# A change to a kernel

A Trainium2 kernel in raw Bass. Each change is traced through the code before it is run; then its result is given, and at the end why.

## The inputs

From the reference program:

~~~python
D_MODEL = 1024
BATCH = 1
SEQ = 512
DEPTH = 2
GRID_W = 64
CTX_LEN = 256
HEAD_DIM = 64
N_HEADS_A = 8
N_KV_A = 2
N_HEADS_B = 8
N_KV_B = 2
BRANCH_WIDTH = 512
CONV_K = 3
WINDOW = 128
Q_BLOCK = 128
N_BRANCH = 3
N_EXPERTS = 16
EXPERT_HIDDEN = 1024
CAPACITY_FACTOR = 2
ROPE_BASE = 10000.0
EPS = 1e-6
NEG_INF = -1e30
KV_A = N_KV_A * HEAD_DIM
KV_B = N_KV_B * HEAD_DIM
KV_END = 2 * KV_A + 2 * KV_B
OFF_QA = KV_END
OFF_QB = OFF_QA + N_HEADS_A * HEAD_DIM
OFF_CONV = OFF_QB + N_HEADS_B * HEAD_DIM
OFF_GATE = OFF_CONV + 3 * BRANCH_WIDTH
PROJ_WIDTH = OFF_GATE + N_BRANCH * D_MODEL
DEPTH_2 = 1
A_HEADS = D_MODEL // (2 * HEAD_DIM)
A_KV_HEADS = max(1, A_HEADS // 4)
A_WINDOW = 128
B_HEADS = D_MODEL // (2 * HEAD_DIM)
B_PATTERNS = ((128, 1), (512, 4), (2048, 16))
BLOCK = 128
ROPE_THETA = 10000.0
NEG = -1e30
A_WIDTH = A_HEADS * HEAD_DIM
A_KV_WIDTH = A_KV_HEADS * HEAD_DIM
B_WIDTH = B_HEADS * HEAD_DIM
MIX_WIDTH = A_WIDTH + B_WIDTH
IN_WIDTH = sum(IN_SPLITS)
def setup_inputs(seed=0):
    out = dict(first_inputs(seed))
    for name, value in second_inputs(seed + 1).items():
        if name != "x":
            out[name + "_2"] = value
    return out
def setup_inputs(seed=0):
    import zlib
    import numpy as np
    out = dict(_drawn_inputs(seed))
    spreads = {}
    factors = {'ctx': 3.119,
     'g_mix': 4.549,
     'g_ffn': 5.887,
     'qg_a': 8.0,
     'kg_a': 8.0,
     'qg_b': 8.0,
     'kg_b': 8.0,
     'sink_b': 8.0,
     'norm_gain_2': 2.706,
     'q_norm_a_2': 8.0,
     'k_norm_a_2': 8.0,
     'sinks_a_2': 8.0,
     'q_norm_b_2': 8.0,
     'k_norm_b_2': 8.0}
    for name, (base, spread) in spreads.items():
        noise = np.random.default_rng([zlib.crc32(name.encode()), seed]).standard_normal(out[name].shape)
        drawn = base * np.exp(spread * noise) if base else spread * noise
        out[name] = __import__('jax').numpy.asarray(drawn.astype(out[name].dtype))
    for name, factor in factors.items():
        out[name] = (out[name] * factor).astype(out[name].dtype)
    return out
~~~

## The kernel

This version passes the check below. Parts that the changes do not touch are left out, as marked.

~~~python
from contextlib import ExitStack
import numpy as np
import concourse.bass as bass
from concourse import mybir
F32 = mybir.dt.float32
ALU = mybir.AluOpType
ACT = mybir.ActivationFunctionType
AX = mybir.AxisListType
P = 128
D = 1024
KD = D // P
NX, NC = 512, 256
# ... lines 13 to 28 left out
PB_ADA, PG_MIX, PG_FFN, PCONV, PQK, PEXTRA = 0, 48, 56, 64, 76, 80
SH1, SC1, GT1, SH2, SC2, GT2 = (8 * j for j in range(6))
C_ID, C_PICK, C_ROT, C_HEAD, C_MASK, C_IOTA = 0, 128, 136, 264, 392, 392 + 7 * P
# ... lines 32 to 75 left out
        self.sem, self.at = sem, {k: n + 1 for n, k in enumerate(keys)}
        assert len(self.at) == len(keys)
def program(nc, x, c, ctx_in, c_ctx, w_ada, b_ada, g_mix, g_ffn, w_in, qg_a, kg_a, qg_b, kg_b, sink_b, conv_w,
            w_branch, w_out, w_router, w_e_gate, w_e_up, w_e_down, norm_gain_2, w_in_2, q_norm_a_2, k_norm_a_2,
            sinks_a_2, q_norm_b_2, k_norm_b_2, w_out_2, consts, out):
    with ExitStack() as stack:
        def sb(name, shape):
            return stack.enter_context(nc.sbuf_tensor(name, shape, F32))
        def sem(name):
            return stack.enter_context(nc.semaphore(name))
        ps = stack.enter_context(nc.psum_tensor("ps", [P, 8 * 512], F32))
# ... lines 87 to 118 left out
        idx = stack.enter_context(nc.sbuf_tensor("idx", [P, 12], mybir.dt.uint32))
# ... lines 120 to 124 left out
        ident = con[:, C_ID:C_ID + P]
# ... lines 126 to 148 left out
        mod3 = mod[:].rearrange("p l (k w) -> p l k w", w=2)
# ... lines 150 to 162 left out
        gathered = [[vbuf[:, 0:D], vbuf[:, D:2 * D], merged[:, 0:D]], [merged[:, 0:D], merged[:, D:2 * D]]]
# ... lines 164 to 181 left out
        xs_pair = [hT[:, n * 2 * KD * P:(n + 1) * 2 * KD * P].rearrange("p (k s) -> p k s", k=KD) for n in range(2)]
# ... lines 183 to 315 left out
        def with_modulation(l, jobs):
# ... lines 317 to 334 left out
            return order + [k for _, k in due]
# ... lines 336 to 382 left out
        STREAMS = [(0, "x"), (0, "c"), (1, "x")]
# ... lines 384 to 388 left out
        def event(name, keys):
            return Count(sem(name), keys)
# ... lines 391 to 396 left out
        acc_ready = event("squares_added", STREAMS)
        square_added = event("square_added", list(range(1, KD - 1)))
        lgT_ready = event("logits_copied", STREAMS)
        rtok_ready = event("token_scale_ready", STREAMS)
# ... lines 401 to 418 left out
        p_ready = event("exp_ready", [j + (a,) for j in of("E") for a in range(2)])
        sd_ready = event("sink_shifted", of("K"))
        sx_ready = event("sink_exp_ready", of("K"))
        rc_ready = event("row_sum_inverted", of("Q"))
        bank_jobs = [of("T", "R")[r::2] for r in range(2)]
        bank_of = {j: r for r in range(2) for j in bank_jobs[r]}
        tb_full = [event(f"turned_full{r}", bank_jobs[r]) for r in range(2)]
        tb_done = [event(f"turned_copied{r}", bank_jobs[r]) for r in range(2)]
        pv_done = event("values_summed", of("V"))
        oT_ready = event("outT_ready", of("O"))
        sig_ready = event("gate_sigmoid", of("gate", "silg"))
        gate_used = event("gate_used", of("branch", "silg"))
        ada_copied = event("modulation_copied", [j for j in of("adf") if j[3] == 3] + of("rsum"))
        ada_done = event("modulation_ready", of("adft", "adag"))
        acc_used = event("modulation_chunk_used", of("acc"))
        sil_sig = sem("cond_sigmoid")
        sil_ready = sem("cond_ready")
        aff_max, aff_exp = event("router_max", STREAMS), event("router_exp", STREAMS)
        aff_ready = event("router_softmax", STREAMS)
        picked, chosen_ready = event("tokens_picked", STREAMS), event("chosen_ready", STREAMS)
        tok_ready = event("tok_ready", of("tok"))
        TILES_OF = {"x": (0, NX // P), "c": (NX // P, NT // P)}
        SPAN = {"x": (0, NX), "c": (NX, NT)}
        rows_written = {(l, st): sem(f"rows_written{l}{st}") for l, st in STREAMS}
        rows_landed = {(l, st): sem(f"rows_landed{l}{st}") for l, st in STREAMS}
        xt_ready, out_added = event("x_in_token_order", of("xt")), event("out_added", of("wt"))
        ROUNDS = E // QUAD
        job = {}
        used, parts = [0] * 5, [0] * 5
        turn = [0]
        SIDE_BANK = [3072, 3584]
        HALF_ORDER = [("eg", 0), ("eu", 0), ("eg", 1), ("eu", 1), ("ed", 0), ("ed", 1)]
        def first_pieces(i):
            at = {}
            def put(u, *pieces):
                at.setdefault(u, []).extend(pieces)
            if i > 0:
                outs = [("out", i - 1, d) for d in range(KD)] + [("outc", i - 1, n) for n in range(4)]
                for n, p in enumerate(outs):
                    put(1 + n // 2, p)
            for k in range(4):
                put(9 + k, ("ht", i, k))
            if i + 1 < ROUNDS:
                put(16, ("in", i + 1, 0), ("ht", i, 4), ("ht", i, 5))
                put(17, ("ht", i, 6), ("in", i + 1, 1), ("ht", i, 7))
                for d in range(2, KD):
                    put(16 + d, ("in", i + 1, d))
            else:
                put(16, ("ht", i, 4), ("ht", i, 5))
# ... lines 468 to 474 left out
        for u in range(AHEAD):
            for part in range(2):
                FIRST_STEPS.append(("product", 0, "eg", 0, u, part))
# ... lines 478 to 482 left out
        for u in range(AHEAD):
            FIRST_STEPS.append(("product", 0, "eg", 0, u, "c"))
# ... lines 485 to 506 left out
        def first_copied(p):
            return {"in": first_in, "inc": first_in, "ht": first_turned, "out": first_added_out, "outc": first_added_out}[p[0]]
        def first_bank(p):
            return SIDE_BANK[FIRST_PIECES.index(p) % 2]
        def side_pieces(i):
            at = {}
            if i > 0:
                for d in range(KD):
                    at.setdefault(2 * d + 2, []).append(("out", i - 1, d))
            if i + 1 == ROUNDS:
                for d in range(6):
                    at[42 + d] = [("out", i, d, 0)]
            else:
                for d, r in enumerate((20, 22, 24, 26, 28, 30, 34, 38)):
                    at.setdefault(r, []).append(("in", i + 1, d))
            at.setdefault(28, []).append(("ht", i, 0))
            at.setdefault(37, []).append(("ht", i, 1))
            return at
        WEIGHT_ORDER = [("eg", 0), ("eu", 0), ("eg", 1), ("eu", 1), ("ed", 0), ("ed", 1)]
        PAIR_STEPS = []
        PAIR_STEPS += [("piece", ("in", 0, 0))]
        for i in range(ROUNDS):
# ... lines 529 to 534 stand in the diff
        PAIR_STEPS += [("piece", ("out", ROUNDS - 1, d, 0)) for d in (6, 7)]
        PAIR_STEPS += [("piece", ("out", ROUNDS - 1, d, 1)) for d in range(KD)]
        PIECES = [s[1] for s in PAIR_STEPS if s[0] == "piece" and s[1][0] != "ht"]
        pair_used = event("pair_chunk_used", [s[1:] for s in PAIR_STEPS if s[0] == "chunk"])
        piece_full = event("piece_full", PIECES)
        pair_turned = event("pair_hidden_turned", [s[1] for s in PAIR_STEPS if s[0] == "piece" and s[1][0] == "ht"])
        pair_copied = event("pair_hidden_copied", [("ht", i, p) for i in range(ROUNDS) for p in range(2)])
# ... lines 542 to 548 stand in the diff
            x, y = (0, 2048) if i % 2 == 0 else (2048, 0)
# ... lines 550 to 556 stand in the diff
        last_in = [None] * (RING + MORE)
        chunk_prev = []
        in_turn = []
        ring_count = [0]
        second_first = {}
        chunk_at = []
        chunk_end = []
        chunk_key = {}
        def second_place(r):
            if r in ONCE_AT:
                return RING + EARLY + LATE + ONCE_AT.index(r)
            if r == 0:
                in_turn.extend(range(RING, RING + EARLY))
                in_turn.extend((ring_count[0] + k) % RING for k in range(RING))
                in_turn.extend(range(RING + EARLY, RING + EARLY + LATE))
            in_turn.append(in_turn.pop(0))
            return in_turn[-1]
        def add_chunk(key, dmas, s=None):
            n = len(chunks)
            if s is None:
                s = ring_count[0] % RING
                ring_count[0] += 1
# ... lines 579 to 600 left out
        EXPERT_W = {"eg": w_e_gate, "eu": w_e_up, "ed": w_e_down}
# ... lines 602 to 616 left out
        def expert_loads(l, i, r, s):
            if l == 0:
                w, half, kk, pair = ROUND[0][r]
                return [(e, bass.AP(EXPERT_W[w].tensor, i * (D * FH) + ((2 * pair + e) * D + kk * 2 * P) * FH + half * 512,
# ... lines 621 to 623 left out
            if s == GAPS:
                return [(q, bass.AP(EXPERT_W[w].tensor, at + q // 2 * D * FH + q % 2 * 512, [[FH, P], [1, 512]])) for q in range(4)]
            if s in SPLIT:
                line = [[NC, 4], [1, NC]] if s == IN_XT else [[1, FH]]
                return [(e, bass.AP(EXPERT_W[w].tensor, at + e * D * FH, [[FH, P]] + line)) for e in range(2)]
            return [(0, bass.AP(EXPERT_W[w].tensor, at, [[FH, P], [D * FH, 2], [1, FH]]))]
# ... lines 630 to 767 left out
        def _(pe):
# ... lines 769 to 775 left out
            def keep_clock(b, n):
                for _ in range(n):
                    pe.matmul(ps[:, b:b + NX], ident, iota, start=True, stop=True)
# ... lines 779 to 815 left out
            def need(ev, key):
                pe.wait_ge(ev.sem, ev.at[key])
# ... lines 818 to 831 left out
            def run(j):
# ... lines 833 to 852 left out
                elif kind == "xt":
                    t, h = j[2:]
                    b = begin(j, SIDE)
                    for n in range(4):
                        mm = pe.transpose(ps[:, b + n * P:b + (n + 1) * P], xT[:, 4 * h + n, t * P:(t + 1) * P], ident)
# ... lines 858 to 932 left out
                elif kind == "pv":
# ... lines 934 to 936 left out
                    part(pe.transpose(ps[:, b:b + rows], prob[0:rows, l, 0:P], ident[0:rows, 0:rows]), j)
# ... lines 938 to 956 left out
                elif kind == "rb":
                    pe.wait_ge(s_router, 16 * (l + 1))
                    need(ada_done, ("adag", l, SH2 // 8))
                    b = begin(j)
                    for k in range(KD):
                        mm = pe.matmul(ps[0:E, b:b + 2], wr[:, k, :], mod3[:, l, SH2 + k, :], start=k == 0, stop=k == KD - 1)
# ... lines 963 to 989 left out
                elif kind == "lt":
# ... lines 991 to 993 left out
                    for t in range(t0, t1):
                        o = b + (t - t0) * E
                        mm = pe.transpose(ps[:, o:o + E], lgT[:, t * P:(t + 1) * P], ident[0:E, 0:E])
                    part(mm, j)
                elif kind == "tok":
                    t = j[2]
                    b = begin(j)
                    for k in range(KD):
                        mm = pe.transpose(ps[:, b + k * P:b + (k + 1) * P], xT[:, k, t * P:(t + 1) * P], ident)
                    part(mm, j)
                elif kind == "affT":
# ... lines 1005 to 1007 left out
                    for t in range(t0, t1):
                        o = b + (t - t0) * P
                        mm = pe.transpose(ps[0:GROUPS[j[2]] * E, o:o + P], copies[j[2]][:, t - t0].rearrange("p g e -> p (g e)"), ident)
# ... lines 1011 to 1030 left out
                elif kind == "S":
                    u = UNITS[l][j[2]]
                    q, k, _ = attn_bufs(l, u["br"])
# ... lines 1034 to 1043 left out
                elif kind == "T":
# ... lines 1045 to 1048 left out
                    for n, m in enumerate(range(2 * j[3], min(2 * j[3] + 2, len(u["tiles"])))):
                        for a in range(2):
                            o = b + (2 * n + a) * P
                            mm = pe.transpose(ps[:, o:o + P], scored(j[1], j[2], a, u)[:, m * P:(m + 1) * P], ident)
                    mm.then_inc(tb_full[bank_of[j]].sem, 1)
                elif kind == "R":
                    need(rc_ready, ("Q",) + j[1:])
                    b = begin_bank(j)
                    for g in range(4):
                        mm = pe.transpose(ps[:, b + g * P:b + (g + 1) * P], sq[:, g * P:(g + 1) * P], ident)
                    mm.then_inc(tb_full[bank_of[j]].sem, 1)
                elif kind == "V":
# ... lines 1061 to 1067 left out
                    if not late:
                        for r in range(2):
                            last = [t for t in bank_jobs[r] if t[0] == "T" and t[1] == l and t[2] // 2 == h]
                            if last:
                                need(tb_done[r], last[-1])
# ... lines 1073 to 1088 left out
            def experts_first():
                for slot in (HEAD_SUMS, SIDE):
                    pe.wait_ge(free[slot], used[slot])
                def piece(p):
# ... lines 1093 to 1099 left out
                    if kind == "in":
                        pe.wait_ge(rows_landed[0, "x"], 32 * (i + 1))
                        if i > 0:
                            pe.wait_ge(rows_landed[0, "c"], 16 * (i + 1))
                        for g in range(3 if i else 2):
                            mm = pe.transpose(ps[:, b + g * P:b + (g + 1) * P], gathered[0][g][:, n * P:(n + 1) * P], ident)
                    elif kind == "inc":
                        pe.wait_ge(rows_landed[0, "c"], 16)
                        for h in range(2):
                            d = 2 * n + h
                            mm = pe.transpose(ps[:, b + h * P:b + (h + 1) * P], gathered[0][2][:, d * P:(d + 1) * P], ident)
# ... lines 1111 to 1113 left out
                    elif kind == "ht":
                        pe.wait_ge(first_hidden.sem, first_hidden.at[i, n // 4])
                        for g in range(3):
                            mm = pe.transpose(ps[:, b + g * P:b + (g + 1) * P], hid[:, n // 4, g, n % 4 * P:(n % 4 + 1) * P], ident)
# ... lines 1118 to 1129 left out
                def set_clear(i, w, half):
                    if w == "eg" and half == 0 and i > 0:
# ... lines 1132 to 1134 left out
                    elif w == "eg" and half == 1:
# ... lines 1136 to 1140 left out
                for step in FIRST_STEPS:
# ... lines 1142 to 1144 left out
                    _, i, w, half, kk, sub = step
                    if step[1:] == (0, "eg", 0, 0, 0):
# ... lines 1147 to 1154 left out
                    if sub == 0:
                        last = ("ht", i, 2 * kk + 1) if w == "ed" else ("in", i, 2 * kk + 1)
                        need(first_copied(last), last)
# ... lines 1158 to 1179 left out
                for t in range(4):
                    mm = pe.matmul(ps[:, b + 2 * t:b + 2 * t + 2], h3[:, 0, t * P:(t + 1) * P], ones[:, 0:2], start=True, stop=True)
                part(mm, ("nsum", 1))
                b = begin(("norm", 1, "mix", 0))
                keep_clock(b, 1)
                need(factor_ready, 1)
                part(pe.matmul(ps[:, b:b + NX], ones[:, :], sq[:, 0:NX], start=True, stop=True), ("norm", 1, "mix", 0))
                for p in FIRST_PIECES[-2:]:
                    pe.wait_ge(first_added_out.sem, first_added_out.at[p])
            def experts_second():
                keep_clock(pair_bank("eg", 0, 0), 4)
                def piece(p):
                    kind, i, n = p[0:3]
                    if kind == "ht":
                        need(pair_hidden, (i, n))
                        b = pair_bank("ht", n, i)
                        for k in range(KD):
                            mm = pe.transpose(ps[:, b + k * P:b + (k + 1) * P], hid[:, n, k // 4, k % 4 * P:(k % 4 + 1) * P], ident)
                        mm.then_inc(pair_turned.sem, 1)
                        return
                    at = PIECES.index(p)
# ... lines 1201 to 1207 stand in the diff
                    else:
                        pairs = (0, 1) if len(p) == 3 else p[3:4]
                        need(pair_out, (i, pairs[-1]))
                        need(pair_weighted, i)
                        for g in pairs:
                            mm = pe.matmul(ps[:, b:b + NX], ye[:, g, n * P:(n + 1) * P], gTx[:, g, :], start=g == pairs[0], stop=g == pairs[-1])
                    mm.then_inc(piece_full.sem, 1)
                def bank_clear(i, w, pair):
                    if (w, pair) == ("eg", 0) and i > 0:
                        need(pair_in, ("in", i, KD - 1))
                    if (w, pair) in (("eg", 0), ("eu", 0)) and i > 0:
                        if w == "eg":
                            need(pair_copied, ("ht", i - 1, 1))
                        else:
                            need(pair_out, (i - 1, 0))
                    elif (w, pair) == ("eg", 1) and i > 0:
                        need(pair_out, (i - 1, 1))
                    elif (w, pair) == ("eu", 1):
                        need(pair_hidden, (i, 0))
                    elif w == "ed":
                        need(pair_copied, ("ht", i, pair))
                def first_raw(d):
                    if d == 0:
# ... lines 1231 to 1233 left out
                    need(hpre, (2, "mix", d, 0))
                    b = BANK[job[RAW[0]][0]]
                    mm = pe.matmul(ps[:, b:b + NX], ring3(slot)[:, d, 0:P], m3[:, d, 0:NX], start=d == 0, stop=d == KD - 1)
                    if d == KD - 1:
                        part(mm, RAW[0])
                        chunk_end[cn] = (full[job[RAW[0]][0]], job[RAW[0]][2])
                    b = BANK[job["norm", 2, "mix"][0]]
                    need(sq_ready, ("n", 2, "mix", d))
                    mm = pe.matmul(ps[:, b:b + NX], ones[:, :], h3[:, d, 0:NX], start=d == 0, stop=d == KD - 1)
                    if d == KD - 1:
                        part(mm, ("norm", 2, "mix"))
                for step in PAIR_STEPS:
                    if step[0] == "piece":
                        piece(step[1])
                        if step[1][0:2] == ("out", ROUNDS - 1) and step[1][3] and step[1][2] >= 3:
                            first_raw(step[1][2] - 3)
                        continue
                    _, i, w, pair, k = step
                    if k == 0:
                        bank_clear(i, w, pair)
                    b = pair_bank(w, pair, i)
# ... lines 1255 to 1262 stand in the diff
                            s0 = pair * P + e * CX
                            to = ps[e * CX:(e + 1) * CX, b + h * 512:b + (h + 1) * 512]
                            if slot == IN_XT:
                                to = to.rearrange("p (h f) -> p h f", h=2)
                            mm = pe.matmul(to, lhs[:, k, s0:s0 + CX], second_weights(slot, e, h),
                                           start=k == 0, stop=k == KD - 1, tile_position=(0, e * CX))
                    mm.then_inc(pair_used.sem, 1)
                    chunk_end[n] = (pair_used.sem, pair_used.at[step[1:]])
                for d in range(KD - 3, KD):
                    first_raw(d)
            pe.wait_ge(s_ident, 16)
            pe.wait_ge(s_cond, 32)
            b = begin(("cond", 0))
            part(pe.transpose(ps[:, b:b + 2 * KD], cond, ident[0:2 * KD, 0:2 * KD]), ("cond", 0))
            pe.wait_ge(s_x, 32)
            for d in range(KD):
                b = begin(("xT", d))
                for t in range(6):
                    mm = pe.transpose(ps[:, b + t * P:b + (t + 1) * P], tok[:, t, d * P:(d + 1) * P], ident)
                part(mm, ("xT", d))
            run(("pv", 0))
# ... lines 1284 to 1291 left out
            for j in PLAN[2][1:]:
                run(j)
        @block.sync
        def _(sp):
            def load(n):
                slot = chunk_at[n][0]
                if chunk_prev[n] is not None:
                    done, value = chunk_end[chunk_prev[n]]
                    sp.wait_ge(done, value)
                if n - LOOPC[0] in FIRST_PLACES:
                    done, value = chunk_end[LOOPC[0] - 1]
                    sp.wait_ge(done, value)
                elif second_first.get(slot) != n:
                    pass
                elif slot == IN_XT:
                    sp.wait_ge(hpre.sem, hpre.at[1, "mix", KD - 1, NX])
                elif slot == IN_KQ or slot == GAPS:
                    sp.wait_ge(acc_ready.sem, acc_ready.at[1, "x"])
                elif slot == MIDDLE - 1:
                    sp.wait_ge(xw_ready.sem, xw_ready.at["wout", 1, KD - 1, "x"])
                elif slot == MIDDLE:
                    sp.wait_ge(rows_written[1, "x"], 64)
                elif MIDDLE < slot <= SCRATCH:
                    sp.wait_ge(chosen_ready.sem, chosen_ready.at[1, "x"])
                    sp.wait_ge(rows_landed[1, "x"], 32)
                elif slot >= RING:
                    sp.wait_ge(gate_used.sem, gate_used.at["branch", 1, 1, KD - 1])
                for at, src in chunks[n]:
                    if len(at) == 2:
                        dst = expert_dst(at[0], slot, at[1])
                    else:
                        rows, k, ks, cs = at
                        dst = ring3(slot, k)[rows, ks, cs]
                    sp.dma_start(dst, src).then_inc(w_full[slot], 16)
            def write_rows(l, st, a, e):
                for t in range(a, e):
                    r = (t - TILES_OF[st][0]) * P
                    sp.wait_ge(tok_ready.sem, tok_ready.at["tok", l, t])
                    sp.dma_start(rows[l, st][r:r + P, :], token_rows[l][:, t, :]).then_inc(rows_written[l, st], 16)
            sp.dma_start(con[:, 0:C_ROT], consts[:, 0:C_ROT]).then_inc(s_ident, 16)
            sp.dma_start(tok[:, 0:4, :], x[0].rearrange("(t p) d -> p t d", p=P)).then_inc(s_x, 16)
            sp.dma_start(tok[:, 4:6, :], ctx_in[0].rearrange("(t p) d -> p t d", p=P)).then_inc(s_x, 16)
            for n in range(RING + 4):
                load(n)
            sp.dma_start(con[:, C_ROT:C_HELD], consts[:, C_ROT:C_HELD]).then_inc(s_const, 16)
            end = RING + 4
            for n in range(end, LOOPC[0] + 3):
                load(n)
            write_rows(0, "x", 0, 2)
            load(LOOPC[0] + 3)
# ... lines 1342 to 1351 left out
            for r in ONCE_AT[:later] + ONCE_AT[later + 1:]:
                load(LOOPC[1] + r)
            for n in range(LOOPC[1] + EARLY, len(chunks)):
                if second_first.get(MIDDLE - 1) == n:
                    load(LOOPC[1] + ONCE_AT[later])
                if second_first.get(MIDDLE) == n:
                    write_rows(1, "x", 0, 4)
                if n - LOOPC[1] not in ONCE_AT:
                    load(n)
            for j in of("wt"):
                m, t = j[2:]
                sp.wait_ge(out_added.sem, out_added.at[j])
                sp.dma_start(out[0, t * P:(t + 1) * P, m * CH:(m + 1) * CH], xtok[t][:, m, :]).then_inc(s_out, 16)
            sp.wait_ge(s_out, 16 * len(of("wt")))
        @block.gpsimd
        def _(pool):
            phases = [0]
            def meet():
                phases[0] += 1
                pool.sem_inc(s_phase, 1)
                pool.wait_ge(s_phase, 4 * phases[0])
            def fetch_rows(l, i, groups):
                for g in groups:
                    m = 2 * i + g if g < 2 else 8 + i
                    pool.indirect_dma_start(gathered[l][g], None, rows[l, "xxc"[g]],
                                            bass.IndirectOffsetOnAxis(idx[:, m:m + 1], 0)).then_inc(rows_landed[l, "xxc"[g]], 16)
            load_params(pool, 1)
            pool.dma_start(wr[:, :, :], w_router[0].rearrange("(k p) e -> p k e", p=P)).then_inc(s_router, 16)
            for l in range(DEPTH):
                if l == 1:
                    pool.wait_ge(oT_ready.sem, oT_ready.at["O", 1, 2 * TILES[1] - 1])
                    pool.dma_start(con[:, C_COS:C_HELD], consts[:, C_COS2:C_END]).then_inc(s_rope2, 16)
                    pool.dma_start(con[:, C_MASK:C_MASK + 6 * P], consts[:, C_MASK2:C_COS2]).then_inc(s_rope2, 16)
                    meet()
                pool.wait_ge(rows_written[l, "x"], 64)
                pool.wait_ge(chosen_ready.sem, chosen_ready.at[l, "x"])
                fetch_rows(l, 0, (0, 1))
                if l == 0:
                    pool.wait_ge(rows_written[0, "c"], 32)
                    pool.wait_ge(chosen_ready.sem, chosen_ready.at[0, "c"])
                    fetch_rows(0, 0, (2,))
                    pool.wait_ge(first_full.sem, first_full.at["inc", 0, 3])
                    fetch_rows(0, 1, (0, 1, 2))
                    for i in range(2, ROUNDS):
                        pool.wait_ge(first_full.sem, first_full.at["in", i - 1, KD - 1])
                        fetch_rows(0, i, (0, 1, 2))
# ... lines 1398 to 1404 stand in the diff
                self.eng, self.step, self.n, self.phases = eng, step_sem, 0, 0
            def do(self, ins, ev=None, key=None):
                if ev is None:
                    self.n += 1
                    ins.then_inc(self.step, 1)
                    self.eng.wait_ge(self.step, self.n)
                else:
                    ins.then_inc(ev.sem, 1)
                    self.eng.wait_ge(ev.sem, ev.at[key])
            def need(self, ev, key):
                self.eng.wait_ge(ev.sem, ev.at[key])
            def read(self, key):
                slot, _, value = job[key]
                self.eng.wait_ge(full[slot], value)
                return BANK[slot]
            def release(self, key):
                self.eng.sem_inc(free[job[key][0]], 1)
            def meet(self):
                self.phases += 1
                self.eng.sem_inc(s_phase, 1)
                self.eng.wait_ge(s_phase, 4 * self.phases)
        @block.scalar
        def _(act):
            A = Engine(act, act_step)
            sc = nc.scalar
            def func(o, i, f, **kw):
                return sc.activation(o, i, f, **kw)
# ... lines 1432 to 1444 left out
            def root(to, key, w, n):
                b = A.read(key)
                A.do(func(to[:, 0:w], ps[:, b:b + w], ACT.Sqrt, bias=epsn[:, n == D:(n == D) + 1]), rms_ready, key)
                A.release(key)
            def norm(ph, w, parts):
# ... lines 1450 to 1453 left out
                for a, e in parts:
                    for d in range(KD):
                        A.need(hpre, ph + (d, a))
                        A.do(func(h3[:, d, a:e], h3[:, d, a:e], ACT.Identity, bias=mod3[:, l, SH1 + d, a // 512:a // 512 + 1],
                                  scale=amp4[:, l, 0, d, a // 512:a // 512 + 1]), h_ready, ph + (d, a))
            def into_second():
                A.need(amp_ready, (2, 0))
                for d in range(KD):
                    A.need(pair_added, ("out", ROUNDS - 1, d, 1))
                    A.do(func(m3[:, d, 0:NX], xT[:, d, 0:NX], ACT.Identity, bias=zero3[:, d, 0:1], scale=amp4[:, 2, 0, d, 0:1]),
# ... lines 1464 to 1467 left out
            def run(j):
# ... lines 1469 to 1475 left out
                elif kind == "nc":
                    key = ("norm", 1, "mix", NX)
                    b = A.read(key)
                    A.do(func(rs[:, NX:NT], ps[:, b:b + NC], ACT.Sqrt, bias=epsn[:, 1:2]), rms_ready, key)
# ... lines 1480 to 1529 left out
                elif kind == "ss":
# ... lines 1531 to 1537 left out
                    A.do(func(rtok[:, t0:t1], sums, ACT.Sqrt, bias=epsn[:, 1:2]), rms_ready, j)
# ... lines 1539 to 1543 left out
                elif kind == "tok":
# ... lines 1545 to 1547 left out
                    A.do(func(token_rows[l][:, t, :], ps[:, b:b + D], ACT.Identity, scale=rtok[:, t:t + 1]), tok_ready, j)
# ... lines 1549 to 1565 left out
                elif kind == "E":
                    u = UNITS[j[1]][j[2]]
                    for a in range(2):
                        A.need(s_ready, ("S",) + j[1:] + (a,))
                        A.do(func(scored(j[1], j[2], a, u), scored(j[1], j[2], a, u), ACT.Exp, bias=stats(nms, j[2] // 4, u, a), scale=-1.0,
# ... lines 1571 to 1593 left out
            def experts_first():
                def taken(p):
                    act.wait_ge(first_full.sem, first_full.at[p])
                    b = first_bank(p)
                    kind, i, n = p
                    if kind == "in":
                        for w_, (a, e) in enumerate(((0, 2 * P), (2 * P, 3 * P))[0:2 if i else 1]):
                            ins = func(xs3[:, n, a:e], ps[:, b + a:b + e], ACT.Identity, bias=mod3[:, 0, SH2 + n, w_:w_ + 1],
                                       scale=amp4[:, 0, 1, n, w_:w_ + 1])
                            if w_ or i == 0:
                                A.do(ins, first_in, p)
                            else:
                                A.do(ins)
                    elif kind == "inc":
                        for h in range(2):
                            d = 2 * n + h
                            ins = func(xs3[:, d, 2 * P:3 * P], ps[:, b + h * P:b + (h + 1) * P], ACT.Identity,
                                       bias=mod3[:, 0, SH2 + d, 1:2], scale=amp4[:, 0, 1, d, 1:2])
                            if h:
                                A.do(ins, first_in, p)
                            else:
                                A.do(ins)
                    else:
                        A.do(sc.copy(hidT[:, n, :], ps[:, b:b + 3 * P]), first_turned, p)
                def sigmoid(i, half):
                    act.wait_ge(first_used.sem, first_used.at[i, "eg", half, 3])
                    A.do(func(hid[:, half, 0:3, :], ps[:, SET[0]:SET[0] + 3 * 512].rearrange("p (g f) -> p g f", g=3), ACT.Sigmoid),
                         first_sig, (i, half))
                def squares(h, sides):
                    last = ROUNDS - 1
                    for a, e in sides:
                        for d in range(4 * h, 4 * h + 4):
                            p = ("out", last, d) if a == 0 else ("outc", last, d // 2)
# ... lines 1627 to 1632 left out
                for d in range(KD):
                    taken(("in", 0, d))
                for m in range(4):
                    taken(("inc", 0, m))
                for i in range(ROUNDS):
                    sigmoid(i, 0)
                    for k in range(3):
                        taken(("ht", i, k))
                    sigmoid(i, 1)
                    taken(("ht", i, 3))
                    if i + 1 < ROUNDS:
                        for p in (("in", i + 1, 0), ("ht", i, 4), ("ht", i, 5), ("ht", i, 6), ("in", i + 1, 1), ("ht", i, 7),
                                  ("in", i + 1, 2), ("in", i + 1, 3)):
                            taken(p)
                        output(i, 0)
                        for d in range(4, KD):
                            taken(("in", i + 1, d))
                    else:
                        for k in range(4, KD):
                            taken(("ht", i, k))
                        output(i, 0)
                        squares(0, halves(NT))
                    output(i, 1)
                A.do(func(tmpc[:, 0:1], epsn[:, 1:2], ACT.Sqrt))
                squares(1, [(0, NX)])
                b = A.read(("nsum", 1))
                A.do(func(rtok[:, 0:4], ps[:, b:b + 8].rearrange("p (t z) -> p t z", z=2)[:, :, 0], ACT.Sqrt, bias=epsn[:, 1:2]),
                     rms_ready, ("norm", 1, "mix", 0))
                A.release(("nsum", 1))
                squares(1, [(NX, NT)])
            def experts_second():
# ... lines 1664 to 1671 stand in the diff
                    if i > 0:
                        A.need(pair_turned, ("ht", i - 1, pair))
                    b = pair_bank("eg", pair, i)
                    A.do(func(hid[:, pair, 0:2, :], ps[:, b:b + D].rearrange("p (g f) -> p g f", g=2), ACT.Sigmoid), pair_sig, (i, pair))
                def turned(i, pair):
                    A.need(pair_turned, ("ht", i, pair))
                    if i > 0:
                        A.need(pair_used, (i - 1, "ed", pair, KD - 1))
                    b = pair_bank("ht", pair, i)
                    A.do(sc.copy(hid_pair[:, :, pair * P:(pair + 1) * P], ps[:, b:b + D].rearrange("p (k s) -> p k s", k=KD)),
                         pair_copied, ("ht", i, pair))
                def output(i, pair):
                    A.need(pair_used, (i, "ed", pair, KD - 1))
                    if i > 0:
                        A.need(piece_full, ("out", i - 1, KD - 1))
                    b = pair_bank("ed", pair, i)
                    A.do(sc.copy(ye[:, pair, :], ps[:, b:b + D]), pair_out, (i, pair))
                for d in range(KD):
# ... lines 1690 to 1695 stand in the diff
                    sigmoid(i, 1)
                    for p in ins[2:4]:
                        taken(p)
                    for p in ins[4:5]:
                        taken(p)
                    turned(i, 0)
                    for p in ins[5:7]:
                        taken(p)
                    turned(i, 1)
                    for p in ins[7:]:
                        taken(p)
                    output(i, 0)
                    output(i, 1)
            for j in FIRST:
                run(j)
            for l in range(DEPTH):
                norm((l, "mix"), NT, halves(NT)[0:2 - l])
                for j in PLAN[l]:
                    run(j)
                if l == 1:
                    A.meet()
# ... lines 1717 to 1721 left out
        def _(dve):
# ... lines 1723 to 1775 left out
            def modulation_group(j):
                l, g = j[1:]
                b = V.read(j)
                bias = pv[:, l, PB_ADA + 8 * g:PB_ADA + 8 * (g + 1)].rearrange("p (r h) -> p r h", h=2)
                for w in range(2):
                    ins = v.tensor_tensor(mod3[:, l, 8 * g:8 * (g + 1), w].rearrange("p (r h) -> p r h", h=2),
                                          ps[:, b + 8 * w:b + 8 * (w + 1)].rearrange("p (h r) -> p r h", h=2), bias, ALU.add)
# ... lines 1783 to 1787 left out
                for m, (sc_, gain_at) in enumerate(((SC1, PG_MIX), (SC2, PG_FFN))):
                    if 8 * g == sc_:
                        gain = pv[:, l, gain_at:gain_at + KD].unsqueeze(2).broadcast_to([P, KD, 2])
                        V.do(v.scalar_tensor_tensor(amp4[:, l, m], mod3[:, l, sc_:sc_ + KD, :], 1.0, gain, ALU.add, ALU.mult))
                        V.do(v.tensor_scalar(amp4[:, l, m], amp4[:, l, m], D ** 0.5, None, ALU.mult), amp_ready, (l, m))
            def modulation_first(j):
                g = j[2]
                b = V.read(j)
                for h in range(2):
                    bias = pv[:, 0, PB_ADA + 8 * g + h:PB_ADA + 8 * (g + 1):2].unsqueeze(2).broadcast_to([P, 4, 2])
                    ins = v.tensor_tensor(mod3[:, 0, 8 * g + h:8 * (g + 1):2, :],
                                          ps[:, b + 8 * h:b + 8 * (h + 1)].rearrange("p (r w) -> p r w", w=2), bias, ALU.add)
# ... lines 1800 to 1804 left out
                if g == 1:
                    gain = pv[:, 0, PG_MIX:PG_MIX + KD].unsqueeze(2).broadcast_to([P, KD, 2])
                    V.do(v.scalar_tensor_tensor(amp4[:, 0, 0], mod3[:, 0, SC1:SC1 + KD, :], 1.0, gain, ALU.add, ALU.mult))
# ... lines 1808 to 1811 left out
            def run(j):
# ... lines 1813 to 1833 left out
                elif kind == "pv":
                    params(1)
                    V.do(v.tensor_reduce(of_group[:, :], ident.rearrange("p (g e) -> p g e", e=E), AX.X, ALU.add))
                    V.do(v.tensor_reduce(of_expert[:, :], ident.rearrange("p (g e) -> p e g", e=E), AX.X, ALU.add))
# ... lines 1838 to 1907 left out
                elif kind == "rb":
# ... lines 1909 to 1918 left out
                    V.do(v.tensor_scalar(diag[:, 0, :], ident[0:E, 0:E], bcol[:, 0:1], None, ALU.mult))
                    V.do(v.tensor_scalar(diag[:, 1, :], ident[0:E, 0:E], bcol[:, 1:2], None, ALU.mult), diag_ready, j)
# ... lines 1921 to 1938 left out
                elif kind == "wout":
# ... lines 1940 to 1942 left out
                    V.do(v.scalar_tensor_tensor(xT[:, d, a:e], ps[:, b:b + e - a], mod3[:, l, GT1 + d, a // 512:a // 512 + 1],
# ... lines 1944 to 2058 left out
            def choose(l, st, b):
# ... lines 2060 to 2067 left out
                V.do(v.tensor_copy(idx[:, lo:lo + n], chosen[:, 0, lo:lo + n]), chosen_ready, (l, st))
# ... lines 2069 to 2086 left out
            def experts_first():
                def added(p):
# ... lines 2089 to 2091 left out
                    if kind == "out":
                        V.do(v.scalar_tensor_tensor(xT[:, n, 0:NX], ps[:, b:b + NX], mod3[:, 0, GT2 + n, 0:1], xT[:, n, 0:NX],
                                                    ALU.mult, ALU.add), first_added_out, p)
                        return
                    for d in (2 * n, 2 * n + 1):
                        o = b + d % 2 * NC
                        ins = v.scalar_tensor_tensor(xT[:, d, NX:NT], ps[:, o:o + NC], mod3[:, 0, GT2 + d, 1:2], xT[:, d, NX:NT],
# ... lines 2099 to 2103 left out
                def hidden(i, half, w):
                    g = hid[:, half, 0:3, :]
                    at = SET[0 if w == "eg" else 1]
                    banks = ps[:, at:at + 3 * 512].rearrange("p (g f) -> p g f", g=3)
                    if w == "eg":
# ... lines 2109 to 2116 left out
                for i in range(ROUNDS):
# ... lines 2118 to 2122 left out
                    hidden(i, 0, "eg")
# ... lines 2124 to 2127 left out
                    hidden(i, 1, "eg")
                    hidden(i, 1, "eu")
                last = ROUNDS - 1
# ... lines 2131 to 2138 left out
                for p in [("out", last, d) for d in range(4)] + [("outc", last, n) for n in range(2)]:
# ... lines 2140 to 2143 left out
                for d in range(4, KD):
                    added(("out", last, d))
# ... lines 2146 to 2148 left out
                added(("outc", last, 2))
                V.need(rms_ready, ("norm", 1, "mix", 0))
                V.do(v.reciprocal(rtok[:, 0:4], rtok[:, 0:4]))
                V.do(v.tensor_tensor(sq[:, 0:NX].rearrange("p (t f) -> p t f", f=P), ident.unsqueeze(1).broadcast_to([P, 4, P]),
                                     rtok[:, 0:4].unsqueeze(2).broadcast_to([P, 4, P]), ALU.mult), factor_ready, 1)
                added(("outc", last, 3))
# ... lines 2155 to 2160 left out
            def experts_second():
                def added(i, d, *pair):
                    p = ("out", i, d) + pair
                    V.need(piece_full, p)
                    b = SIDE_BANK[PIECES.index(p) % 2]
                    V.do(v.scalar_tensor_tensor(xT[:, d, 0:NX], ps[:, b:b + NX], mod3[:, 1, GT2 + d, 0:1], xT[:, d, 0:NX],
                                                ALU.mult, ALU.add), pair_added, p)
                def hidden(i, pair, w):
                    g = hid[:, pair, 0:2, :]
                    b = pair_bank(w, pair, i)
                    if w == "eg":
# ... lines 2172 to 2175 left out
                    if w == "eg":
# ... lines 2177 to 2179 left out
                for i in range(ROUNDS):
# ... lines 2181 to 2183 left out
                    hidden(i, 0, "eg")
# ... lines 2185 to 2191 left out
                    hidden(i, 1, "eg")
# ... lines 2193 to 2225 left out
~~~

## The check

Each version is built for the chip and then run in the instruction-level simulator with its race detector on. The run must end, and the outputs must be finite and agree with the reference within bounds. A version can fail by a data race, a semaphore race, a deadlock, NaN or inf, wrong values, a read of memory that it has not written, or a refusal by the build. The simulator fills memory that was never written with NaN and refuses most reads of bytes that still belong to an earlier tile.

## Change 1, to the kernel above

~~~diff
--- before.py
+++ after.py
@@ -529,6 +529,7 @@
             pieces_at = side_pieces(i)
             if i == 0:
                 pieces_at.update({d - 1: [("in", 0, d)] for d in range(1, KD)})
+                pieces_at.update({d + 8: [("inb", 0, d)] for d in range(KD)})
             for r in range(len(WEIGHT_ORDER) * KD):
                 PAIR_STEPS += [("piece", p) for p in pieces_at.get(r, [])]
                 PAIR_STEPS.append(("chunk", i) + WEIGHT_ORDER[r // KD] + (r % KD,))
@@ -542,7 +543,7 @@
         pair_sig = event("pair_gate_sigmoid", [(i, p) for i in range(ROUNDS) for p in range(2)])
         pair_hidden = event("pair_hidden", [(i, p) for i in range(ROUNDS) for p in range(2)])
         pair_out = event("pair_out_copied", [(i, p) for i in range(ROUNDS) for p in range(2)])
-        pair_in = event("pair_in_copied", [p for p in PIECES if p[0] == "in"])
+        pair_in = event("pair_in_copied", [p for p in PIECES if p[0] in ("in", "inb")])
         pair_added = event("pair_out_added", [p for p in PIECES if p[0] == "out"])
         pair_weighted = event("pair_gates_placed", list(range(ROUNDS)))
         def pair_bank(w, pair, i):
@@ -550,7 +551,7 @@
             return {("eg", 0): x, ("eu", 0): 1024, ("eg", 1): y, ("eu", 1): x, ("ht", 0): 1024, ("ed", 0): 1024,
                     ("ht", 1): y, ("ed", 1): x}[w, pair]
         def evacuated(p):
-            return {"out": pair_added, "in": pair_in}[p[0]]
+            return {"out": pair_added, "in": pair_in, "inb": pair_in}[p[0]]
         LOOPC = {}
         chunks = []
         landed = [0] * (RING + MORE)
@@ -1201,7 +1202,13 @@
                     b = SIDE_BANK[at % 2]
                     if at >= 2:
                         need(evacuated(PIECES[at - 2]), PIECES[at - 2])
-                    if kind == "in":
+                    if kind == "in" and i == 0:
+                        pe.wait_ge(rows_landed[1, "x"], 16)
+                        mm = pe.transpose(ps[:, b:b + P], gathered[1][0][:, n * P:(n + 1) * P], ident)
+                    elif kind == "inb":
+                        pe.wait_ge(rows_landed[1, "x"], 32)
+                        mm = pe.transpose(ps[:, b:b + P], gathered[1][1][:, n * P:(n + 1) * P], ident)
+                    elif kind == "in":
                         pe.wait_ge(rows_landed[1, "x"], 32 * (i + 1))
                         for g in range(2):
                             mm = pe.transpose(ps[:, b + g * P:b + (g + 1) * P], gathered[1][g][:, n * P:(n + 1) * P], ident)
@@ -1255,8 +1262,8 @@
                     n = LOOPC[1] + i * RLEN + ROUND[1].index((w, pair, k))
                     slot, value = chunk_at[n]
                     pe.wait_ge(w_full[slot], value)
-                    if (i, w, pair) == (0, "eg", 0):
-                        need(pair_in, ("in", 0, k))
+                    if i == 0 and w == "eg":
+                        need(pair_in, (("in", "inb")[pair], 0, k))
                     lhs = hid_pair if w == "ed" else xs_pair[i % 2]
                     for h in range(2):
                         for e in range(2):
@@ -1398,7 +1405,8 @@
                     pool.dma_start(wr[:, :, :], w_router[1].rearrange("(k p) e -> p k e", p=P)).then_inc(s_router, 16)
                 else:
                     for i in range(1, ROUNDS):
-                        pool.wait_ge(piece_full.sem, piece_full.at["in", i - 1, KD - 1])
+                        last = ("in" if i > 1 else "inb", i - 1, KD - 1)
+                        pool.wait_ge(piece_full.sem, piece_full.at[last])
                         fetch_rows(1, i, (0, 1))
         class Engine:
             def __init__(self, eng, step_sem):
@@ -1664,8 +1672,9 @@
                 def taken(p):
                     A.need(piece_full, p)
                     b = SIDE_BANK[PIECES.index(p) % 2]
-                    _, i, n = p
-                    A.do(func(xs_pair[i % 2][:, n, :], ps[:, b:b + 2 * P], ACT.Identity, bias=mod3[:, 1, SH2 + n, 0:1],
+                    kind, i, n = p
+                    a, e = (0, 2 * P) if i else (0, P) if kind == "in" else (P, 2 * P)
+                    A.do(func(xs_pair[i % 2][:, n, a:e], ps[:, b:b + e - a], ACT.Identity, bias=mod3[:, 1, SH2 + n, 0:1],
                               scale=amp4[:, 1, 1, n, 0:1]), pair_in, p)
                 def sigmoid(i, pair):
                     A.need(pair_used, (i, "eg", pair, KD - 1))
@@ -1690,6 +1699,8 @@
                     taken(("in", 0, d))
                 for i in range(ROUNDS):
                     sigmoid(i, 0)
+                    for d in range(KD if i == 0 else 0):
+                        taken(("inb", 0, d))
                     ins = [("in", i + 1, d) for d in range(KD)] if i + 1 < ROUNDS else []
                     for p in ins[0:2]:
                         taken(p)
~~~

### Trace

1. The hunks in order.
 - Hunk 1 adds eight pieces `("inb", 0, d)` at chunk positions r = 8..15 of round 0.
 - Hunk 2 adds the `inb` keys to the event `pair_in`.
 - Hunk 3 maps `inb` to `pair_in` in `evacuated`.
 - Hunk 4 splits the round-0 transposes. `in` reads `gathered[1][0]` after `rows_landed[1, "x"] >= 16`, and `inb` reads `gathered[1][1]` after 32. Each writes 128 columns of a side bank.
 - Hunk 5 makes the round-0 `eg` chunks of pair 1 wait on `inb`.
 - Hunk 6 moves the round-1 fetch behind `("inb", 0, KD-1)`.
 - Hunk 7 makes `taken` write 128 columns of `xs_pair[0]` per round-0 piece.
 - Hunk 8 has ScalarE take the `inb` pieces after `sigmoid(0, 0)`.

2. Step table. E = 16 experts at four per round gives several rounds (index i up to `ROUNDS - 1`). For i = 0, `side_pieces(0)` holds no `out`; it puts `("in", 1, d)` at 20, 22, 24, 26, 28, 30, 34, 38 and `ht` at 28 and 37. The first update fills 0..6 with `in` d = 1..7 and the second fills 8..15. Does `update` overwrite anything? The keys 0..6 and 8..15 are disjoint from 20 and above, so nothing is lost.

3. Side banks. `PIECES` now begins with `in` 0..7 at indices 0..7, then `inb` 0..7 at 8..15, then `("in", 1, 0)` at 16. TensorE and ScalarE both take the bank from `PIECES.index(p) % 2`, and VectorE's `added` does likewise. The shift of eight keeps parity, and both sides compute it from the same list. Piece `inb` 0 waits for the evacuation of index 6, `("in", 0, 6)`; `inb` 2 waits for `inb` 0. ScalarE's increment comes from the read itself, so a bank is rewritten only after its reader finished.

4. Event values. `pair_in` keys follow `PIECES`: `in` 0..7 have values 1..8, `inb` 9..16, `("in", 1, 0)` 17. ScalarE's order is the printed `taken(("in", 0, d))` loop, then `sigmoid(0, 0)`, then `inb` 0..7, then `ins[0:2]`. That is the same order, from one engine, so the count means what its key says. `piece_full` is incremented by TensorE alone in list order, also consistent.

5. Can the new order deadlock? At r = 10 TensorE waits on `inb` 0's evacuation. ScalarE reaches it after `sigmoid(0, 0)`, which needs `pair_used` for `(0, "eg", 0, 7)`, issued at r = 7. That is already past, and the `if i > 0` wait does not apply. ScalarE then needs only `piece_full` of `inb` 0, issued at r = 8. For `inb` 7, at r = 15, TensorE needs `inb` 5, whose piece was at r = 13. Next, `ins[0:2]` are at r = 20 and 22 and `sigmoid(0, 1)` needs the chunk at r = 23; no backward dependency appears. No cycle.

6. Coverage of `xs_pair[0]`. With `s0 = pair * P + e * CX`, pair 0 reads columns 0..127 and pair 1 reads 128..255. An `in` piece writes `(0, P)`, an `inb` piece `(P, 2 * P)`. The chunk `(0, "eg", 0, k)` waits on `in` k, and `(0, "eg", 1, k)` on `inb` k. In `WEIGHT_ORDER`, `eu` of each pair follows `eg` of that pair on the same queue, so all k have been waited for. Every byte is written before its first use.

7. Overwrite of the gathered rows. Pool now waits for `piece_full.at["inb", 0, 7]` before `fetch_rows(1, 1, (0, 1))`. That value is 16, above all the round-0 `in` pieces. TensorE's transposes complete in program order, so both gathered buffers are finished with. In the middle round i = 2 the key is `("in", 1, 7)`, and the wait for the data is `32 * (i + 1)`, the total of all gathers issued. These close.

8. Operands. The transpose writes `ps[:, b:b + P]`, fp32, one bank, from SBUF with `ident`. The activation reads 128 columns and writes 128, with `e - a = 128`. For i > 0, `a, e = 0, 2 * P` restores the old form. Legal on both engines.

9. The value 16. Which increments can meet `pe.wait_ge(rows_landed[1, "x"], 16)`? Pool runs `fetch_rows(l, 0, (0, 1))`, whose loop issues one `indirect_dma_start` into `gathered[1][0]` and at once another into `gathered[1][1]`, both with `.then_inc(rows_landed[1, "x"], 16)`. `rows_landed` has one semaphore per stream, not per group, and no wait stands between the two gathers. The semaphore can rise from 0 to 32 with both in flight.

10. Does the Pool queue order them? The Trainium skill's page "DMA: Bandwidth & Descriptors" says a DMA's 16 is a sum of separate engine completions, that the 16 engines are unordered against each other, and that two in-flight DMAs sharing one semaphore let a wait pass before the earlier has landed. Ten engines done with group 0 and six of those done with group 1 make 16 while part of `gathered[1][0]` is missing. Issue order does not repair this.

11. Does another wait cover it? Before the first `("in", 0, 0)` transpose, `experts_second` shows `keep_clock` and then `piece`; at index 0 there is no evacuation wait. The loads' wait for `rows_landed[1, "x"] >= 32` on the sync queue concerns slots `MIDDLE < slot <= SCRATCH`, and the piece does not wait for those weights before reading; the chunk wait comes after it in `PAIR_STEPS`. So TensorE can read `merged[:, 0:D]` while group 0 is still being written. The old wait of 32 was the full total, which only both completions can reach; the `inb` wait of 32 is still sound.

12. Weighing. Steps 2 to 8 find nothing against the reorder, the banks, the counts or the operands. Step 9 leaves one fault: a threshold of 16 on a semaphore that two unordered gathers raise by 16 each. The underlying read of `gathered[1][0]` is also unordered with its writer, but the fault sits in the wait itself, which different increments can meet, so a semaphore race is the expected first report. Wrong values would require the timing to actually hit; the ambiguity exists on every schedule with both gathers in flight. The forecast is a semaphore race, with some chance that the detector treats one queue's DMAs as ordered and the version passes.

Verdict before the run: it fails with a semaphore race (chance of passing: 14 in 100).

### Result

The version failed with a semaphore race.

~~~text
SemaphoreRace: PE (I-7586) waits for semaphore $195 rows_landed1x >= 16, which can be met by Pool (I-11695) (incremented it to 16) and also by Pool (I-11698) (incremented it to 32): on hardware the wait may pass after either.
~~~

## Trying a fix

Step 9 found this fault. Semaphore $195, `rows_landed1x`, is awaited by TensorE for 16, while Pool I-11695 and Pool I-11698 are the two gathers of `fetch_rows(l, 0, (0, 1))`. The repair has to order the second gather behind the first one's full count, which needs no new semaphore.

~~~diff
--- before.py
+++ after.py
@@ -1393,5 +1393,8 @@
                 pool.wait_ge(rows_written[l, "x"], 64)
                 pool.wait_ge(chosen_ready.sem, chosen_ready.at[l, "x"])
-                fetch_rows(l, 0, (0, 1))
+                fetch_rows(l, 0, (0,))
+                if l == 1:
+                    pool.wait_ge(rows_landed[1, "x"], 16)
+                fetch_rows(l, 0, (1,))
                 if l == 0:
                     pool.wait_ge(rows_written[0, "c"], 32)
~~~

Pool issues the gather into `gathered[1][1]` only after 16 is reached, so its increments come after those that TensorE's wait counts. The value 16 then means that `gathered[1][0]` has landed. All totals stay 32 per round, and the first gather waits for nothing new, so no cycle arises. The remaining risk is a second fault in left-out lines, such as another use of the memory that the later `inb` pieces write. A pass is likely. Chance of passing: 87 in 100.

The patched version passed the check.

The run confirms that the simulator's check, race detector included, accepts the kernel once Pool waits for 16 between the two gathers; it was not run on a chip. The patch cures the fault, with more order than needed: the second gather's issue now waits for the first to land, so their overlap is given up. The sentence before the patch that the repair has to order the second gather behind the first is too strict: a semaphore of its own for each of the two gathers, with each wait on the semaphore of the gather it needs, would remove the fault and leave both in flight. The split pieces stay. For layer 0 the call is split with no wait between, and there the printed waits count totals.

## Why change 1 failed

For a wait for at least a count, an increment that it does not count is safe when it is ordered after the wait, or after the increments that the wait counted. The second gather was ordered after neither. The message names the two increments that can meet the wait, and the Trainium skill's page "DMA: Bandwidth & Descriptors" gives the hazard: two DMAs in flight on one semaphore can let a wait pass before the earlier has landed.

Before the change, `32 * (i + 1)` asked for the sum of all gathers issued by then. With the wait for 16, the transpose on a chip could read stale rows; no run shows that.

The trace in hindsight. Steps 9 and 10 decided it, and step 11 rightly found no other wait before the first transpose and kept the wait for 32 as sound. Recounted: `inb` at positions 8 to 15, `PIECES` indices 8 to 15, `pair_in` values 9 to 16, `piece_full` 16 for the last `inb`; these hold. The round count in step 2 rests on `QUAD`, whose line is left out. The doubt in step 12, that one queue's DMAs might count as ordered, is settled by the message. The patched version keeps the split pieces and their banks and passes, which agrees with steps 2 to 8 in the simulator.

To carry over. When a wait for the total of several DMAs is lowered to wait for the first alone, check whether the others increment the same semaphore and are ordered neither after that wait nor after the first DMA's increments; if so, the partial count does not say which DMA landed.
